# A change to a kernel

A Trainium2 kernel in Tile. Each change is traced through the code before it is run; then its result is given, and at the end why.

## The inputs

From the reference program:

~~~python
D_MODEL = 1024
BATCH = 1
SEQ = 512
DEPTH = 1
EPS = 1e-6
A_HEAD_DIM = 64
A_HEADS_PER_GROUP = 4
A_GROUPS = ((128, 1), (512, 4), (2048, 16))
A_HEADS = A_HEADS_PER_GROUP * len(A_GROUPS)
A_WIDTH = A_HEADS * A_HEAD_DIM
A_OUT = A_HEADS_PER_GROUP * A_HEAD_DIM
A_ROT_DIM = A_HEAD_DIM // 4
A_ROPE_THETA = 500000.0
B_HEADS = 8
B_NOPE = 64
B_ROPE = 32
B_QK = B_NOPE + B_ROPE
B_V = 64
B_Q_RANK = 512
B_KV_RANK = 256
B_ROPE_THETA = 10000.0
B_BLOCK = 128
B_OUT = B_HEADS * B_V
D_FF = 4 * D_MODEL
IN_A = 3 * A_WIDTH
IN_B = B_Q_RANK + B_KV_RANK + B_ROPE
IN_G = 2 * D_MODEL
IN_TOTAL = IN_A + IN_B + IN_G
CHUNK = 64
Q_BLOCK = 128
NEG_BIG = -1e30
EXP_CLIP = 60.0
D_MIX = D_MODEL
N_MIXERS = 4
GROUP_W = D_MIX // N_MIXERS
S5_CH = 16
S5_GROUPS = GROUP_W // S5_CH
S5_STATE = 64
S5_DT_MIN = 1e-3
S5_DT_MAX = 1e-1
HG_HEADS = 4
HG_DH = GROUP_W // HG_HEADS
FOX_HEADS = 4
FOX_DH = GROUP_W // FOX_HEADS
ML_HEADS = 4
ML_DH = GROUP_W // ML_HEADS
ML_CONV = 4
F32 = jnp.float32
def setup_inputs(seed=0):
    out = dict(first_inputs(seed))
    for name, value in second_inputs(seed + 1).items():
        if name != "x":
            out[name + "_2"] = value
    return out
def setup_inputs(seed=0):
    import zlib
    import numpy as np
    out = dict(_drawn_inputs(seed))
    spreads = {}
    factors = {'b_gate': 7.981,
     's5_lambda_re_2': 64.0,
     's5_c_re_2': 2.726,
     'mix_gain_2': 5.301,
     'ln_mix_pre_2': 3.481,
     'ln_mix_post_2': 4.694,
     'ln_ffn_pre_2': 4.369,
     'ln_ffn_post_2': 22.994,
     's5_b_re_2': 2.791,
     's5_b_im_2': 2.947,
     's5_c_im_2': 5.696}
    for name, (base, spread) in spreads.items():
        noise = np.random.default_rng([zlib.crc32(name.encode()), seed]).standard_normal(out[name].shape)
        drawn = base * np.exp(spread * noise) if base else spread * noise
        out[name] = jnp.asarray(drawn.astype(out[name].dtype))
    for name, factor in factors.items():
        out[name] = (out[name] * factor).astype(out[name].dtype)
    return out
~~~

## The kernel

This version passes the check below. Parts that the changes do not touch are left out, as marked.

~~~python
import math
from contextlib import ExitStack, contextmanager
import numpy as np
import concourse.bass as bass
import concourse.tile as tile
from concourse import mybir
from concourse._compat import with_exitstack
F32 = mybir.dt.float32
F32R = mybir.dt.float32r
BF16 = mybir.dt.bfloat16
U32 = mybir.dt.uint32
I32 = mybir.dt.int32
# ... lines 13 to 179 left out
def program(ctx: ExitStack, tc: tile.TileContext, A, out):
# ... lines 181 to 188 left out
    gpool = ctx.enter_context(tc.tile_pool(name="glob", bufs=1))
    psum = ctx.enter_context(tc.tile_pool(name="ps", bufs=1, space=bass.MemoryType.PSUM))
# ... lines 191 to 204 left out
    def acc():
        return psum.tile([128, 512], F32, name="acc", tag="acc", bufs=4)
    def mps():
        return psum.tile([128, 512], F32, name="mps", tag="mps", bufs=2)
    def ops():
        return psum.tile([128, 512], F32, name="ops", tag="ops", bufs=2)
# ... lines 211 to 225 left out
        tiles = []
# ... lines 227 to 230 left out
            tiles.append((new("wraw", F32, WB[0]), new("whi", F32R, WB[1]), new("wlo", F32R, WB[1]),
                          UOFF[key], n, len(r)))
# ... lines 233 to 254 left out
        PE.matmul(ps, lhsT=w[0], rhs=x[0], start=first, stop=False)
        PE.matmul(ps, lhsT=w[0], rhs=x[1], start=False, stop=False)
        PE.matmul(ps, lhsT=w[1], rhs=x[0], start=False, stop=last)
# ... lines 258 to 270 left out
    def lin(ps, w, xs, ts=ALL, ks=None):
# ... lines 272 to 274 left out
    def lin_fm(xs, keys, eng=DVE):
        ps = acc()
# ... lines 277 to 299 left out
    def layer(ms, keys, xs, sink, first=0, carry=None, last=0, post=None, nxt=None, ahead=(), late=None):
# ... lines 301 to 303 left out
        if head:
            before, pre = carry
            A, B = head[:len(head) // 2], head[len(head) // 2:]
            half = lambda i: (ops if i in spare else acc)()[:, 0:256]
# ... lines 308 to 349 left out
        if tail:
            ws = {m: wtile(keys(m)) for m in tail}
            pss = {m: acc() for m in tail}
# ... lines 353 to 455 left out
        ps = mps()
# ... lines 457 to 464 left out
        def sink(self, m, ps, ts, part=None):
# ... lines 466 to 488 left out
                h = gpool.tile([128, 4, 256], F32, name="hr", tag="hr", bufs=2)
# ... lines 490 to 549 left out
    def mix1(new):
# ... lines 551 to 568 left out
        zp = [acc() for _ in range(NZ)]
# ... lines 570 to 610 left out
        for m in range(8):
# ... lines 612 to 615 left out
            pa, pb = acc(), acc()
# ... lines 617 to 627 left out
    def mixers1(xs, zs, r_tm, rho, RX, rp, maskb, shpick):
        fill = Fill(2)
# ... lines 630 to 632 left out
        def proj_v(g):
# ... lines 634 to 636 left out
            for j in range(5 if g == 0 else 4):
                ps = acc()
# ... lines 639 to 656 left out
        def proj_qk(g, nm):
# ... lines 658 to 660 left out
            for j in range(4):
                ps = acc()
# ... lines 663 to 692 left out
        def proj_qr():
            us = ktiles([wunit("uqr")], 0, 256)
            for j in range(4):
                ps = acc()
# ... lines 697 to 712 left out
        def proj_vb():
            us = ktiles([wunit("uv")], 0, 512)
            for j in range(4):
                ps = acc()
# ... lines 717 to 719 left out
        def proj_pair(p):
            w = wtile([("uq", p)])
            ps = acc()
# ... lines 723 to 730 left out
            ps = acc()
# ... lines 732 to 740 left out
        class ItemA:
# ... lines 742 to 755 left out
            def scores(self):
# ... lines 757 to 759 left out
                S, self.P = acc(), u("P")
# ... lines 761 to 794 left out
            def out(self):
                g, jp, e = self.g, self.j0 // 2, self.e
                if (g, jp) not in pos:
                    pos[g, jp] = ops()
# ... lines 799 to 835 left out
        def combine_a():
            for a in range(2):
                ps = acc()
# ... lines 839 to 845 left out
        class ItemB:
            def __init__(self, p, i, e):
                self.p, self.i, self.e = p, i, e
            def scores(self):
# ... lines 850 to 852 left out
                S = acc()
# ... lines 854 to 866 left out
            def out(self):
                p, i, e = self.p, self.i, self.e
                if i == 0 and e == 0:
                    pos["b", p] = ops()
# ... lines 871 to 875 left out
                if i == 3 and e == 1:
# ... lines 877 to 880 left out
                    ends.append(lambda: self.end(o))
            def end(self, o):
                tp = mps()
                for i in range(4):
                    PE.transpose(tp[:, 128 * i:128 * i + 128], o[:, 128 * i:128 * i + 128], ident)
                OB.append(split(tp, nm="ob", tag="h"))
# ... lines 887 to 889 left out
        def gate(m, tag):
            w, ps = wtile([("G", m)]), acc()
# ... lines 892 to 904 left out
        for g in range(3):
            fill.plan.extend([proj_v(g), proj_qk(g, "q"), proj_qk(g, "k")])
        fill.plan.extend([mixed([proj_qr(), proj_vb()], (0, 0, 1, 0, 1, 0, 1, 1)), proj_pair(0)] + [gate(m, "g") for m in order[0:2]])
        fill(15)
# ... lines 909 to 917 left out
        for n in range(len(items) + 4):
            if n < len(items):
                if n >= 16 and (n - 16) % 8 == 0:
                    p = (n - 16) // 8
                    if p < 3:
                        fill.plan.append(proj_pair(p + 1))
                    else:
                        fill.plan.extend(gate(m, "z") for m in order[2:14])
                items[n].scores()
                fill(fills[n] if n < 16 else 1 if n % 8 in (1, 3) or n >= 40 and n % 2 else 0)
# ... lines 928 to 941 left out
        fill(2)
        for f in ends:
            f()
        fill.plan.extend(gate(m, "g") for m in order[14:16])
        while fill.plan:
            fill()
        return gates, OA, OB
    def groups(sizes, tiles, xs, sink, carry, down, hid, post, nxt, between=()):
# ... lines 950 to 1157 left out
    def mix2(carry, old, new, s5):
# ... lines 1159 to 1186 left out
        layer(list(range(8)), lambda m: [("out2", m)], Y, po.sink, ahead=ahead, late=lambda: NC.end(1),
              last=TAIL, post=po, nxt=nxt)
        return po, nxt
    def mixers2(xs, rt, rh, RX, first, s5, p2, pc, wglu, causal, hm, one256):
        def fm(nm, m, sink, eng=DVE):
            w, ps = wtile([(nm, m)], eng), acc()
            lin(ps, w, xs, ks=range(0, 4))
            yield
            lin(ps, w, xs, ks=range(4, 8))
            sink(m, ps)
            yield
        def tm(nm, sink, n=256, eng=DVE):
            us = wrows(nm, n, eng)
            for j in range(4):
                ps = acc()
                lin_tm(ps[:, 0:n], xs, tokpick(0, j), us, 0, n)
                sink(j, ps)
                yield
        fill = Fill()
        plan = fill.plan
        def traced(engine, since):
            ins = nc.cur_bb.bb.instructions
            k = next(k for k in reversed(range(len(ins))) if ins[k] is since)
            return [i for i in ins[k + 1:] if i.engine == engine and i.opcode == "Activation"]
        def last(engine):
            return next(i for i in reversed(nc.cur_bb.bb.instructions) if i.engine == engine)
        def two(nm, tag="u"):
            ts = [u(nm, tag=tag), u(nm, tag=tag)]
            return ts, [ts[j // 2][:, 256 * (j % 2):256 * (j % 2) + 256] for j in range(4)]
        f4 = lambda a: a.rearrange("p (b c) -> p b c", b=4)
        hsl = lambda h: slice(64 * h, 64 * h + 64)
        ACTE = mybir.EngineType.Activation
        mark = last(ACTE)
        UB = []
        for mt in range(2):
            UB.append(u("ub", tag="h"))
            for b in range(4):
                for i in range(4):
                    (ACT.copy if i % 2 else DVE.tensor_copy)(f4(UB[mt])[32 * i:32 * i + 32, b, :],
                                                             first["s5u", mt][32 * b:32 * b + 32, i:T:4])
        def s5_in(hb):
            v = []
            for c in range(2):
                ps = ops()
                for b in range(4):
                    PE.matmul(ps[:, 128 * b:128 * b + 128], lhsT=s5.VM[c][hb][:, 128 * b:128 * b + 128],
                              rhs=UB[hb][:, 128 * b:128 * b + 128], start=True, stop=True)
                v.append(ps)
            C, S = s5.CT[0][hb], s5.CT[1][hb]
            t = [u("s5w", tag="h") for _ in range(4)]
            DVE.tensor_tensor(t[0], v[0], C, op=OP.mult)
            DVE.tensor_tensor(t[1], v[1], S, op=OP.mult)
            DVE.tensor_tensor(t[2], v[1], C, op=OP.mult)
            DVE.tensor_tensor(t[3], v[0], S, op=OP.mult)
            POOL.tensor_tensor(t[0], t[0], t[1], op=OP.add)
            POOL.tensor_tensor(t[2], t[2], t[3], op=OP.subtract)
            DVE.tensor_tensor_scan(t[1], s5.RH[hb], t[0], 0.0, op0=OP.mult, op1=OP.add)
            DVE.tensor_tensor_scan(t[3], s5.RH[hb], t[2], 0.0, op0=OP.mult, op1=OP.add)
            DVE.tensor_tensor(t[0], t[1], C, op=OP.mult)
            DVE.tensor_tensor(t[2], t[3], S, op=OP.mult)
            DVE.tensor_tensor(t[1], t[1], S, op=OP.mult)
            DVE.tensor_tensor(t[3], t[3], C, op=OP.mult)
            X = [u("s5x") for _ in range(2)]
            for x in X:
                POOL.memset(f4(x)[:, :, 0:1], 0.0)
            POOL.tensor_tensor(f4(X[0])[:, :, 1:128], f4(t[0])[:, :, 0:127], f4(t[2])[:, :, 0:127], op=OP.subtract)
            POOL.tensor_tensor(f4(X[1])[:, :, 1:128], f4(t[1])[:, :, 0:127], f4(t[3])[:, :, 0:127], op=OP.add)
            return X
        gf = []
        def s5_out(hb, X):
            ps = ops()
            for b in range(4):
                c_ = slice(128 * b, 128 * b + 128)
                PE.matmul(ps[:, c_], lhsT=s5.TM[hb][:, c_], rhs=UB[hb][:, c_], start=True, stop=False)
                PE.matmul(ps[:, c_], lhsT=s5.CP[0][hb][:, c_], rhs=X[0][:, c_], start=False, stop=False)
                PE.matmul(ps[:, c_], lhsT=s5.CP[1][hb][:, c_], rhs=X[1][:, c_], start=False, stop=True)
            gf.append(u("gf"))
            for b in range(4):
                for i in range(4):
                    ACT.activation(gf[hb][32 * b:32 * b + 32, i:T:4],
                                   ps[32 * i:32 * i + 32, 128 * b:128 * b + 128], AF.Gelu_apprx_tanh)
        ya, ssa = [], SumSq()
        def s5_glu():
            wg = wglu.rearrange("p (k n) -> p k n", k=2)
            for m in range(2):
                ps = ops()
                for k in range(2):
                    PE.matmul(ps, lhsT=wg[:, k, 128 * m:128 * m + 128], rhs=gf[k], start=(k == 0), stop=(k == 1))
                y = u("ya")
                ACT.activation(y, ps, AF.Tanh, scale=0.5)
                DVE.scalar_tensor_tensor(y, y, 1.0, gf[m], op0=OP.add, op1=OP.mult)
                ssa.add(y)
                ya.append(y)
        def s5_norm():
            r = small(4, "r5", 1)
            rsq(r, ssa.sums(), 4 * 256)
            return r
        def s5_end(r):
            RA = spread(r)
            hg_ = CTX.cp.tile([128, 2], F32, name="hgain")
            DVE.tensor_scalar(hg_, pvc("mix_gain_2", 0, 2), 0.5, None, op0=OP.mult)
            YA = []
            for m in range(2):
                DVE.tensor_tensor(ya[m], ya[m], RA, op=OP.mult)
                YA.append(split(ya[m], hg_[:, m:m + 1], tag="g", nm="ya"))
            return YA
        def lower_bounds():
            lbt = CTX.cp.tile([128, 6], F32, name="lbt")
            lg = pvc("hgrn_lb_logits_2", 0, 2)
            DVE.tensor_tensor(lbt[:, 0:2], lg, lg, op=OP.subtract)
            ACT.activation(lbt[:, 0:2], lbt[:, 0:2], AF.Exp)
            DVE.reciprocal(lbt[:, 2:4], lbt[:, 0:2])
            DVE.tensor_tensor(lbt[:, 0:2], lbt[:, 0:2], lbt[:, 2:4], op=OP.mult)
            DVE.tensor_tensor(lbt[:, 2:4], lbt[:, 0:2], lbt[:, 0:2], op=OP.subtract)
            DVE.tensor_scalar(lbt[:, 2:4], lbt[:, 2:4], 0.0, None, op0=OP.max)
            DVE.tensor_scalar(lbt[:, 4:6], lbt[:, 2:4], -1.0, 1.0, op0=OP.mult, op1=OP.add)
            return lbt[:, 2:4], lbt[:, 4:6]
        hk, hf, b64, EX = [None] * 2, [None] * 2, [None] * 2, {}
        hq = [first["hq", m] for m in range(2)]
        def decay(m):
            z = first["hf", m]
            l1, w = u("hl1"), u("hw")
            ACT.activation(l1, z, AF.Abs)
            ACT.activation(l1, l1, AF.Exp, scale=-1.0)
            ACT.activation(l1, l1, AF.Ln, bias=1.0)
            DVE.tensor_scalar(w, z, -1.0, 60.0, op0=OP.mult, op1=OP.min)
            ACT.activation(w, w, AF.Exp)
            ACT.activation(w, w, AF.Ln, scale=lb[:, m:m + 1], bias=1.0)
            POOL.tensor_tensor(w, w, l1, op=OP.subtract)
            DVE.scalar_tensor_tensor(w, z, 0.0, w, op0=OP.min, op1=OP.add)
            DVE.scalar_tensor_tensor(l1, z, 0.0, l1, op0=OP.max, op1=OP.add)
            ACT.activation(l1, l1, AF.Exp, scale=-1.0)
            DVE.tensor_scalar(l1, l1, olb[:, m:m + 1], None, op0=OP.mult)
            hk[m] = l1
            hf[m] = w
        def hscan(m, seg):
            b = u("hb")
            for t0 in range(0, T, seg):
                DVE.tensor_tensor_scan(b[:, t0:t0 + seg], one256[:, 0:seg], hf[m][:, t0:t0 + seg], 0.0,
                                       op0=OP.mult, op1=OP.add)
            return b
        def coarse(m):
            b64[m] = hscan(m, 64)
            for L in (256, 128, 64):
                n = T // (2 * L)
                v4 = lambda a: a.rearrange("p (n s l) -> p n s l", n=n, s=2)
                b = b64[m] if L == 64 else hscan(m, L)
                E = u("hE", tag="h") if L == 64 else b
                b4, e4 = v4(b), v4(E)
                end = CTX.sp.tile([128, 4], F32, name="end", tag="end", bufs=3)[:, 0:n]
                DVE.tensor_copy(end, b4[:, :, 0, L - 1])
                POOL.tensor_tensor(e4[:, :, 0], b4[:, :, 0], end[:, :, None].to_broadcast([128, n, L]),
                                   op=OP.subtract)
                ACT.activation(e4[:, :, 0], e4[:, :, 0], AF.Exp, scale=-1.0)
                ACT.activation(e4[:, :, 1], b4[:, :, 1], AF.Exp)
                EX[L, m] = E
                DVE.tensor_tensor(e4[:, :, 0], e4[:, :, 0], v4(hk[m])[:, :, 0], op=OP.mult)
                DVE.tensor_tensor(e4[:, :, 1], e4[:, :, 1], v4(hq[m])[:, :, 1], op=OP.mult)
        G = CTX.cp.tile([128, 4, 12], F32, name="G")
        _, HV = two("hv", "g")
        def hi_sink(j, ps):
            ACT.activation(HV[j], ps[:, 0:256], AF.Copy, scale=rt[:, j:j + 1])
            DVE.scalar_tensor_tensor(G[:, j, :], ps[:, 256:268], rt[:, j:j + 1], pc("gb"), op0=OP.mult, op1=OP.add)
        LS2 = CTX.cp.tile([128, 4, 12], F32, name="LS2")
        CB = CTX.cp.tile([128, 4, 8], F32, name="CB")
        EM = CTX.cp.tile([128, 4, 4], F32, name="EM")
        def gates_log():
            LS = CTX.cp.tile([128, 4, 12], F32, name="LS")
            ACT.activation(LS, G, AF.Abs)
# ... lines 1356 to 1449 left out
        def s256_scores():
            ts = {}
            for e in range(2):
                rr = slice(64 * e, 64 * e + 64)
                for s in range(2):
                    ps = acc()
# ... lines 1456 to 1468 left out
        def s128_scores():
            ts = []
            for e in range(2):
                rr = slice(64 * e, 64 * e + 64)
                ps = acc()
# ... lines 1474 to 1481 left out
        def s128_out(ts):
            for e in range(2):
                for m in range(2):
                    h = 2 * m + e
                    for j in (1, 3):
                        PE.matmul(reg(j, h), lhsT=ts[e][:, 256 * m + 128 * (j // 2):256 * m + 128 * (j // 2) + 128],
                                  rhs=HV[j - 1][:, hsl(h)], start=start(j), stop=False)
        M2 = []
        def s64_scores():
            for e in range(2):
                rr = slice(64 * e, 64 * e + 64)
                ps = acc()
                for m in range(2):
                    for j in range(4):
                        PE.matmul(ps[0:64, 256 * m + 64 * j:256 * m + 64 * j + 64],
                                  lhsT=EX[64, m][rr, 128 * j:128 * j + 64],
                                  rhs=EX[64, m][rr, 128 * j + 64:128 * j + 128], start=True, stop=True)
                M2.append(u("s64"))
                ACT.copy(M2[e][0:64], ps[0:64])
# ... lines 1501 to 1503 left out
        def diag_mm(ops_, mask):
            for e in range(2):
                rr = slice(64 * e, 64 * e + 64)
                ps = acc()
# ... lines 1508 to 1536 left out
        class Headnorm:
# ... lines 1538 to 1555 left out
            def end(self, i):
                tp = mps()
                for a in range(2):
                    for j in range(2):
                        PE.transpose(tp[:, 256 * a + 128 * j:256 * a + 128 * j + 128],
                                     self.O[i][:, 256 * j + 128 * a:256 * j + 128 * a + 128], ident)
                for a in range(2):
                    g = pvc("mix_gain_2", self.gi + a)
                    hi, lo = (x[:, HALF[i]] for x in self.res[a])
                    src = tp[:, 256 * a:256 * a + 256]
                    ACT.activation(hi, src, AF.Copy, scale=g)
                    DVE.scalar_tensor_tensor(lo, src, g, hi.bitcast(F32), op0=OP.mult, op1=OP.subtract)
# ... lines 1568 to 1573 left out
        def d_scores(h, ncm, blocks, ST):
            m, e = h // 2, h % 2
            rr = slice(64 * e, 64 * e + 64)
            for i in blocks:
                t0, n = 128 * i, T - 128 * i
                ps = acc()
# ... lines 1580 to 1587 left out
                POOL.affine_select(out=E[:, 0:128], in_=E[:, 0:128], pattern=[[1, 128]], compare_op=OP.is_ge,
                                   fill=0.0, base=0, channel_multiplier=-1)
# ... lines 1590 to 1596 left out
        def d_end(m, po, MO):
            for jb in range(2):
                pv_ = po[jb][:, 0:260].rearrange("p (j h d) -> p j h d", j=2, h=2)
                dn = small(4, "dn", 3)
                dnv = dn.rearrange("p (j h) -> p j h", j=2)
                ACT.activation(dnv[:, :, :, None], pv_[:, :, :, 64:65], AF.Abs)
                DVE.tensor_tensor(dnv, dnv, EM[:, 2 * jb:2 * jb + 2, 2 * m:2 * m + 2], op=OP.max)
                DVE.reciprocal(dn, dn)
                DVE.tensor_tensor(MO[jb].rearrange("p (j h d) -> p j h d", j=2, h=4)[:, :, 2 * m:2 * m + 2, :],
                                  pv_[:, :, :, 0:64], dnv[:, :, :, None].to_broadcast([128, 2, 2, 64]), op=OP.mult)
        def c_scores(i, h, P, fl):
            n = 128 * i + 128
            if h == 0:
                fl[i] = small(4, "fl", 3)
            S = acc()
            PE.matmul(S[:, 0:n], lhsT=fqk["fq", h][0:97, 128 * i:n], rhs=fqk["fk", h][0:97, 0:n],
                      start=True, stop=False)
            PE.matmul(S[:, 128 * i:n], lhsT=identb, rhs=causal, start=False, stop=True)
            mx = small(1, "mxf", 6)
            DVE.tensor_reduce(mx, S[:, 0:n], axis=AX.X, op=OP.max, negate=True)
            P[i, h] = u("P", tag="h")
            ACT.activation(P[i, h][:, 0:n], S[:, 0:n], AF.Exp, bias=mx, accum_out=fl[i][:, h:h + 1])
        def c_turn(i, h, P, PT):
            n = 128 * i + 128
            tp = mps()
            for kt in range(i + 1):
                PE.transpose(tp[:, 128 * kt:128 * kt + 128], P[i, h][:, 128 * kt:128 * kt + 128], ident)
            PT[i, h] = u("PT", tag="g")
            (ACT.copy if h % 2 else DVE.tensor_copy)(PT[i, h][:, 0:n], tp[:, 0:n])
        def c_out(i, h, PT, po):
            if h == 0:
                po[i] = ops()
            for kt in range(i + 1):
                PE.matmul(po[i][:, 64 * h:64 * h + 64], lhsT=PT[i, h][:, 128 * kt:128 * kt + 128],
                          rhs=FV[kt][:, 64 * h:64 * h + 64], start=(kt == 0), stop=(kt == i))
        def c_end(i, po, fl, FOj):
            DVE.reciprocal(fl[i], fl[i])
            DVE.tensor_tensor(FOj[i].rearrange("p (h d) -> p h d", h=4),
                              po[i][:, 0:256].rearrange("p (h d) -> p h d", h=4),
                              fl[i][:, :, None].to_broadcast([128, 4, 64]), op=OP.mult)
        plan.extend([tm("hi", hi_sink, 268, POOL), tm("mv", mv_sink, 256, POOL), tm("fv", fv_sink, 256, POOL)])
        plan.append(tm("hg", hg_sink))
        plan.extend([fm("mq", m, conv(0, mq)) for m in range(2)] + [fm("mk", m, conv(1, mk)) for m in range(2)])
        plan.extend([fm("fq", m, fox_sink("fq")) for m in range(2)] + [fm("fk", m, fox_sink("fk")) for m in range(2)])
        plan.append(tm("mo", mo_sink))
        fill(2)
        X0 = s5_in(0)
        with tc.issue_after(mark):
            sets = nc.scalar.preload_act_table_set("natural_log_exp_and_others")
        with tc.issue_after(sets.ins):
            lb, olb = lower_bounds()
            for m in range(2):
                decay(m)
            fill(2)
            gates_log()
            X1 = s5_in(1)
            for m in range(2):
                coarse(m)
        logs = traced(ACTE, sets.ins)
        def logged(f):
            with ExitStack() as st:
                for i in logs:
                    st.enter_context(tc.issue_after(i))
                f()
        fill(4)
        FC = gates_1()
        fill(2)
        logged(lambda: s5_out(0, X0))
        fill(1)
        Frow = gates_2(FC)
        fill(1)
        cm = gates_2b()
        fill(1)
        logged(lambda: s5_out(1, X1))
        gates_3(cm)
        fill(4)
        po = [ops(), ops()]
        reg = lambda j, h: po[j // 2][:, 256 * (j % 2) + 64 * h:256 * (j % 2) + 64 * h + 64]
        s = s256_scores()
        fill(1)
# ... lines 1677 to 1687 stand in the diff
        diag_mm([(hk[m], hq[m]) for m in range(2)], 0)
        for li, L in enumerate((1, 2, 4, 8, 16, 32)):
            fill(1 if li < 4 else 0)
            diag_mm(level(L), li + 1)
            if li == 0:
                YA = s5_end(r)
        for e in range(2):
            DVE.tensor_copy(M2[e][64:128], SSd[e][64:128])
        fill(1)
        HO, _ = two("ho", "h")
        for i in range(2):
            for j in (2 * i, 2 * i + 1):
                for h in range(4):
                    m, e = h // 2, h % 2
                    cd = slice(256 * m + 64 * j, 256 * m + 64 * j + 64)
                    o, end = reg(j, h), j % 2 == 1 and h == 3
                    PE.matmul(o[0:64], lhsT=SSd[e][0:64, cd], rhs=HV[j][0:64, hsl(h)], start=False, stop=end)
                    PE.matmul(o[64:128], lhsT=M2[e][:, cd], rhs=HV[j][:, hsl(h)], start=False, stop=end)
            (ACT.copy if i else DVE.tensor_copy)(HO[i], po[i])
        NB = Headnorm(HO, lambda o, i: DVE.tensor_tensor(o, o, SGt[i], op=OP.mult), rh, 2, "yb")
        fill(1)
        MO, _ = two("mo")
        ST, dpo = {}, {}
        half = CTX.cp.tile([128, 4], F32, name="half")
        POOL.memset(half, 0.5)
        ncm = d_rows(0)
        fill(1)
        for n in range(5):
            if n < 4:
                d_scores(n, ncm, (0, 1), ST)
                fill(1)
                d_scores(n, ncm, (2, 3), ST)
                if n < 3:
                    ncm = d_rows(n + 1)
            if n in (0, 1):
                NB.part(n)
                fill(1)
            if n:
                if n % 2:
                    dpo = [ops(), ops()]
                d_out(n - 1, ST, dpo)
                if n % 2 == 0:
                    d_end(n // 2 - 1, dpo, MO)
            if n in (2, 3):
                NB.end(n - 2)
        while len(plan) > 1:
            fill(1)
        ND = Headnorm(MO, lambda o, i: DVE.scalar_tensor_tensor(o, SOt[i], 1.0, o, op0=OP.add, op1=OP.mult),
                      half, 6, "yd")
        FO, FOj = two("fo", "h")
        NC = Headnorm(FO, None, None, 4, "yc")
        Y = YA + NB.res + ND.res + NC.res
        ahead = []
        def out_ahead(m):
            w, ps = wtile([("out2", m)]), acc()
            ahead.append((ps, w))
            for ks in ((0, 1, 2), (3, 4, 5)):
                lin(ps, w, Y, ks=ks)
                yield
        items = [(i, h) for i in (0, 1, 3, 2) for h in range(4)]
        P, PT, cpo, cfl = {}, {}, {}, {}
        for n in range(len(items) + 4):
            if n < len(items):
                c_scores(*items[n], P, cfl)
            elif n == len(items):
                plan.extend(out_ahead(m) for m in range(4))
            fill(1 if n < 4 or n >= len(items) else 0)
            if 3 <= n < len(items) + 3:
                c_turn(*items[n - 3], P, PT)
# ... lines 1757 to 1770 stand in the diff
                        NC.end(0)
        while plan:
            fill(1)
        return Y, NC, ahead
    def ffn2(carry, old, new):
        pre = carry[1]
        pre.rows()
        R = pre.R
        hid, sil = {}, {}
        def sink(key, ps, ts):
            nm, m = key
            if nm == "gate":
                if m not in sil:
                    sil[m] = u("sil")
                a = sil[m][:, ts]
                DVE.tensor_tensor(a, ps, R[:, ts], op=OP.mult)
                ACT.activation(a, a, AF.Silu)
                return
            if m not in hid:
                hid[m] = u("hidh", F32R, tag="g"), u("hidl", F32R, tag="g")
            hi, lo = (t[:, ts] for t in hid[m])
            a = sil[m][:, ts]
            DVE.tensor_tensor(a, a, ps, op=OP.mult)
            ACT.copy(hi, a)
            DVE.tensor_tensor(lo, a, hi.bitcast(F32), op=OP.subtract)
        po = Post("ln_ffn_post_2", old, new, pre.r)
        groups(FF2, lambda m: [("gate", m), ("up", m)], pre.xs, sink, carry, lambda m, g: ("down", m, g), hid, po, None)
        po.spread(HALF[1])
        po.apply(HALF[1], None)
    hd = [dram.tile([128, KD, T], F32, name=f"hd{i}") for i in range(3)]
    with phase("m1", u=9, z=12):
        carry = mix1(hd[0])
    s5 = S5()
    with phase("f1", u=3, hid=14, s5=6):
        carry = ffn1(carry, hd[0], hd[1], [s5.scalars, lambda: s5.maps(0), lambda: s5.maps(1), s5.tables])
    with phase("m2", u=19):
        carry = mix2(carry, hd[1], hd[2], s5)
    with phase("f2", u=6):
        ffn2(carry, hd[2], out)
def kernel(**inputs):
    import concourse.bacc as bacc
    from concourse.bass_utils import run_bass_kernel_spmd
    arrays = pack(inputs)
    nc = bacc.Bacc("TRN2", target_bir_lowering=False, num_devices=1)
    aps = {n: nc.dram_tensor(f"in_{n}_dram", a.shape, mybir.dt.from_np(a.dtype), kind="ExternalInput").ap()
           for n, a in arrays.items()}
    o = nc.dram_tensor("out_0_dram", (128, KD, T), F32, kind="ExternalOutput").ap()
    with tile.TileContext(nc, schedule_with_timeline_sim=True) as tc:
        program(tc, aps, o)
    r = run_bass_kernel_spmd(nc, [{f"in_{n}_dram": a for n, a in arrays.items()}], core_ids=[0])
    got = r.results[0]["out_0_dram"]
    return np.ascontiguousarray(got.transpose(2, 1, 0).reshape(1, T, D))
~~~

## The check

Each version is built for the chip and then run in the instruction-level simulator with its race detector on. The run must end, and the outputs must be finite and agree with the reference within bounds. A version can fail by a data race, a semaphore race, a deadlock, NaN or inf, wrong values, a read of memory that it has not written, or a refusal by the build. The simulator fills memory that was never written with NaN and refuses most reads of bytes that still belong to an earlier tile. Tile gives a tile its slot at its first write; tiles of one tag take their slots in the order in which the code first writes them, while other ready work may be reordered; a deadlock over slots is found when the kernel is built.

## Change 1, to the kernel above

~~~diff
--- before.py
+++ after.py
@@ -1269,7 +1269,7 @@
         def s5_glu():
             wg = wglu.rearrange("p (k n) -> p k n", k=2)
             for m in range(2):
-                ps = ops()
+                ps = acc()
                 for k in range(2):
                     PE.matmul(ps, lhsT=wg[:, k, 128 * m:128 * m + 128], rhs=gf[k], start=(k == 0), stop=(k == 1))
                 y = u("ya")
@@ -1677,11 +1677,11 @@
         s256_out(s)
         fill(1)
         s = s128_scores()
+        fill(1)
+        s128_out(s)
+        s64_scores()
         s5_glu()
         tanh = last(ACTE)
-        s128_out(s)
-        s64_scores()
-        fill(1)
         with tc.issue_after(tanh):
             ACT.activation(EM, EM, AF.Exp, scale=-1.0)
         r = s5_norm()
@@ -1757,14 +1757,14 @@
             if n == 4:
                 ND.part(0)
                 ND.part(1)
+            if n == 12:
+                ND.end(0)
+                ND.end(1)
             if n >= 4:
                 i, h = items[n - 4]
                 c_out(i, h, PT, cpo)
                 if h == 3:
                     c_end(i, cpo, cfl, FOj)
-                    if i == 0:
-                        ND.end(0)
-                        ND.end(1)
                     if i in (1, 2):
                         NC.part(i // 2)
                     if i == 3:
~~~

### Trace

1. The diff in order.
   - Hunk 1: in `s5_glu`, `ps = ops()` becomes `ps = acc()`, a [128,512] F32 tile, one 2 KiB bank, tag `acc` (4 slots) instead of `ops` (2).
   - Hunk 2: one `fill(1)` moves ahead of `s128_out(s)`. `s5_glu()` and `tanh = last(ACTE)` move behind `s64_scores()`. Tags `acc` and `u` are touched.
   - Hunk 3: `ND.end(0)` and `ND.end(1)` move from the `i == 0` end of `c_out` to `n == 12`, ahead of that trip's `c_out`. Tag `mps` and the tiles of `ND.res` are touched.

2. Operands of hunk 1. Both tags give the same shape and dtype. Each trip m = 0, 1 issues two matmuls, k=0 with start and k=1 with stop, over all 512 columns. The Trainium skill's PSUM page limits an output to one bank of 512 fp32 and says that the first matmul of a group clears its written-bits. The group has its own bank, so no other group's bits are cleared.

3. Does the new `acc` use run out of slots? `s128_scores` takes two tiles and `s64_scores` two; the latter are emptied by `ACT.copy(M2[e][0:64], ps[0:64])`. A plan generator of kind `fm` may hold one across a yield. Trip 0 of the glu writes its tile, and the tanh activation reads it; trip 1 is the same. Three slots serve the glu even with one parked, and no tile's release needs a later glu result. This closes.

4. What happens to `ops`? `po = [ops(), ops()]` fills both slots until `HO[i]` is copied. Formerly the glu drew from the same tag between them. `s128_out` writes `reg(1, h)` in `po[0]` and `reg(3, h)` in `po[1]`; where `s256_out` writes is left out. With the glu gone from the tag, `po` has the two slots to itself, and the next users, the `dpo` tiles, come after the HO copies. The order among writers of `po` (s256_out, s128_out, the `SSd` and `M2` matmuls before the HO copies) is unaltered, so the stateful-looking `start(j)` is called in the same sequence.

5. Are the glu inputs written? `gf[0]` and `gf[1]` come from `s5_out` calls well before; `wglu` is an argument. `ya` and `ssa` are next read in `s5_norm()` and `s5_end(r)`, both still after the glu. `s64_scores` and `s128_out` use `EX`, `HV` and `ts`, none made by the glu.

6. Does `tanh` still name the right instruction? `last(ACTE)` directly follows `s5_glu()` as before, so it names the last ScalarE instruction of the glu. The edge onto the `EM` exponential points backwards, and no glu operand depends on EM. No cycle.

7. Could tag `u` (19 slots) now fill at `ya`? The two gf tiles now live through the two `s64` tiles and the moved fill. Fills before it: 2+2+4+2+1+1+1+4+1+1 = 19. If a unit is one yield, the plan gives hi 4, mv 8, fv 12, hg 16, mq 18 then 20, so the moved unit finishes the second mq. In the old order gf was released earlier, so this point can hold two more tiles. Afterwards, however, the fills of the level loop bring the mk units, while hk, hq, ya and M2 stay live and gf is gone. If mk tiles use this tag, the later level covers the new one. The tags in `conv`, `level` and `ts` are left out, so the total cannot be formed; no printed line gives a cycle.

8. Hunk 3, trips. The items run i = 0, 1, 3, 2 with four heads each. Item 3 (i=0, h=3) is handled at n=7: the old site. At n=11 item 7 ends i=1 and calls `NC.part(0)`, now before `ND.end`. At n=12 `ND.end` runs. At n=15 item 11 ends i=3, where `NC.end(0)` follows. At n=16 the out_ahead plans enter.

9. Is ND.res read before written? `out_ahead` uses `ks` 0 to 5 of `Y = YA + NB.res + ND.res + NC.res`, so ND.res as 4 and 5. It first enters at n=16, four trips after the write. `ND.part(0)` and `(1)` at n=4 precede the end, and `MO` is complete by then.

10. Do slots tangle? At n=12 `c_turn` of item 9 takes an `mps` tile that its copy empties; ND.end then takes two, each emptied by its `hi`/`lo` pair. PT of items 8 and 9 are live in tag `g`; `c_out` of item 8 needs no tile of `g` and no ND result, so it can free its PT if ND.res shares that tag. Headnorm's part lines are left out; a scratch tile held from part to end would be released by an ND.end that needs nothing from NC.

11. Weighing. The riskiest new access is ND.res written at n=12, closed by `elif n == len(items)` admitting its reader at n=16; the remaining doubt is `u` pressure at `ya`. The forecast is a pass.

Verdict before the run: it passes the check (chance of passing: 83 in 100).

### Result

The version passed the check.

## Why change 1 passed

A near version deadlocked:

~~~text
DeadlockException: Deadlock detected!
Tile hr_11599 (needed by I-11600, InstDMACopy from kernel.py::490) is waiting for a slot of tag 'hr' (without tag= or offset=, a tile's tag is its name) of pool 'glob' (bufs=2); all of that tag's slots are held by hr_11375, hr_11377.
Tile whi_10271 (needed by I-10274, InstTensorCopy from kernel.py::242) is waiting for a slot of tag 'whi' (without tag= or offset=, a tile's tag is its name) of pool 'w' (bufs=5); all of that tag's slots are held by whi_10079, whi_10175, whi_9603, whi_9756, whi_9990.
[cut]
~~~

From that version to this one:

~~~diff
--- before.py
+++ after.py
@@ -1270,5 +1270,5 @@
             wg = wglu.rearrange("p (k n) -> p k n", k=2)
             for m in range(2):
-                ps = ops()
+                ps = acc()
                 for k in range(2):
                     PE.matmul(ps, lhsT=wg[:, k, 128 * m:128 * m + 128], rhs=gf[k], start=(k == 0), stop=(k == 1))
~~~

The easiest place to break was the PSUM tag of the moved `s5_glu`. `ops` has `bufs=2`. In the new order `s128_out` precedes the glu, and its loop `for j in (1, 3)` writes `reg(1, h)` in `po[0]` and `reg(3, h)` in `po[1]`. Both slots are then held until the copies into `HO[i]`, after all the `diag_mm` levels. A glu tile from `ops` must wait for those copies.

With `ps = ops()` in that place the build deadlocked. The one differing hunk is this line, so the run ties the fault to it. The printed part of the message names only `hr` and `whi`, later tags stuck behind; it shows no `ops` line. The closing of the cycle is therefore likely: `ya` comes from tag `u`, first written in code order, so later `u` tiles on the way to `HO` wait behind it.

In the old order the glu stood before `s128_out`; likely `po[0]` was then still unwritten and one slot free, but the body of `s256_out` is left out.

`ps = acc()` takes a tag of four slots whose users here are emptied soon. The deciding rule, a slot at first write and first writes of a tag in code order, is the check's. The `ND.end` move is safe too: its `out_ahead` readers join the plan only at n=16.

On a chip. No chip run of this version is shown, and a pass in the simulator leaves that open.

The trace in hindsight. The forecast was right; step 4 decided it, seeing that with the glu off the tag `po` has both `ops` slots. It did not say that a glu still on `ops` would now meet two held slots, and step 11 ranked `ND.res` and `u` pressure above it.

Step 9, "first enters at n=16, four trips after the write", is true of `out_ahead` joining the plan; if one fill runs one yield, as step 7 assumes, the fill at n=16 runs `ks` (0, 1, 2), and entries 4 and 5 are read only at n=17, which leaves more room. Step 4 is loose where it says that `po = [ops(), ops()]` "fills both slots": a slot is given at the first write, and if the call filled both, the glu of the kernel above, which passes, would have had none.

The sum of 19 fills in step 7 recounts correctly. Its "ya" that stays live through the level fills is false: `s5_end(r)` runs at `li == 0` and no printed line reads `ya` after it, while by the same count the mk sinks run at the second and fourth of those fills. The pass settles its doubt about `u` and step 10's about shared slots, for this build. Steps 4, 7 and 10 rested partly on left-out lines.

To carry over. When a block that takes a tile from a two-slot tag moves past the first write of two long-lived tiles of that tag, check whether any slot is left before those tiles are released.
